# A change to a kernel

A Trainium2 kernel in Tile. Each change is traced through the code before it is run; then its result is given, and at the end why.

## The inputs

From the reference program:

~~~python
D_MODEL = 1024
BATCH = 1
SEQ = 256
DEPTH = 1
CHUNK = 64
Q_BLOCK = 128
N_HEADS = 8
Q_LORA = 256
KV_LORA = 128
QK_NOPE = 64
QK_ROPE = 32
V_HEAD = 64
QK_HEAD = QK_NOPE + QK_ROPE
ROPE_THETA = 10000.0
CONV_WIDTH = 512
CONV_K = 3
N_EXPERTS = 32
TOP_K = 4
D_EXPERT = 1024
SWIGLU_LIMIT = 7.0
SWIGLU_ALPHA = 1.702
MOE_BLOCK = 256
RMS_EPS = 1e-6
IN_SPLITS = (Q_LORA, KV_LORA, QK_ROPE, CONV_WIDTH, CONV_WIDTH, CONV_WIDTH, D_MODEL, D_MODEL)
IN_WIDTH = Q_LORA + KV_LORA + QK_ROPE + 3 * CONV_WIDTH + 2 * D_MODEL
kernel_name = 'hybrid_mla_shortconv_moe_adaln_block'
_drawn_inputs = setup_inputs
def setup_inputs(seed: int = 0) -> dict:
    key = jax.random.key(seed)
    ks = jax.random.split(key, 24)
    f32 = jnp.float32
    L, D = DEPTH, D_MODEL
    def nrm(k, shape, scale):
        return jax.random.normal(k, shape, f32) * scale
    x = jax.random.normal(ks[0], (BATCH, SEQ, D), f32)
    c = jax.random.normal(ks[1], (BATCH, D), f32)
    offsets = jax.random.randint(ks[2], (BATCH, 1), 0, 4096, dtype=jnp.int32)
    positions = offsets + jnp.arange(SEQ, dtype=jnp.int32)[None, :]
    return {
        'x': x,
        'c': c,
        'positions': positions,
        'w_ada': nrm(ks[3], (L, D, 6 * D), 0.5 * D ** -0.5),
        'b_ada': nrm(ks[4], (L, 6 * D), 0.01),
        'norm_mix_g': 1.0 + nrm(ks[5], (L, D), 0.05),
        'w_in': nrm(ks[6], (L, D, IN_WIDTH), D ** -0.5),
        'q_norm_g': 1.0 + nrm(ks[7], (L, Q_LORA), 0.05),
        'w_uq': nrm(ks[8], (L, Q_LORA, N_HEADS * QK_HEAD), Q_LORA ** -0.5),
        'kv_norm_g': 1.0 + nrm(ks[9], (L, KV_LORA), 0.05),
        'w_ukv': nrm(ks[10], (L, KV_LORA, N_HEADS * (QK_NOPE + V_HEAD)), KV_LORA ** -0.5),
        'w_up_attn': nrm(ks[11], (L, N_HEADS * V_HEAD, D), (N_HEADS * V_HEAD) ** -0.5),
        'conv_w': nrm(ks[12], (L, CONV_K, CONV_WIDTH), CONV_K ** -0.5),
        'w_up_conv': nrm(ks[13], (L, CONV_WIDTH, D), CONV_WIDTH ** -0.5),
        'w_o': nrm(ks[14], (L, D, D), D ** -0.5),
        'norm_ffn_g': 1.0 + nrm(ks[15], (L, D), 0.05),
        'router_w': nrm(ks[16], (L, D, N_EXPERTS), D ** -0.5),
        'router_b': nrm(ks[17], (L, N_EXPERTS), 0.01),
        'w_gu': nrm(ks[18], (L, N_EXPERTS, D, 2 * D_EXPERT), D ** -0.5),
        'b_gu': nrm(ks[19], (L, N_EXPERTS, 2 * D_EXPERT), 0.01),
        'w_down': nrm(ks[20], (L, N_EXPERTS, D_EXPERT, D), D_EXPERT ** -0.5),
        'b_down': nrm(ks[21], (L, N_EXPERTS, D), 0.01),
        'norm_final_g': 1.0 + nrm(ks[22], (D,), 0.05),
    }
def setup_inputs(seed=0):
    import zlib
    import numpy as np
    out = dict(_drawn_inputs(seed))
    spreads = {}
    factors = {'b_ada': 2.834,
     'q_norm_g': 8.0,
     'kv_norm_g': 7.693,
     'router_b': 18.072,
     'b_gu': 44.879,
     'b_down': 55.45,
     'norm_ffn_g': 3.156}
    for name, (base, spread) in spreads.items():
        noise = np.random.default_rng([zlib.crc32(name.encode()), seed]).standard_normal(out[name].shape)
        drawn = base * np.exp(spread * noise) if base else spread * noise
        out[name] = __import__('jax').numpy.asarray(drawn.astype(out[name].dtype))
    for name, factor in factors.items():
        out[name] = (out[name] * factor).astype(out[name].dtype)
    return out
~~~

## The kernel

This version passes the check below.

~~~python
import math
from contextlib import ExitStack
import concourse.bass as bass
import concourse.tile as tile
from concourse import mybir
from concourse.masks import make_identity
from concourse._compat import with_exitstack
F32 = mybir.dt.float32
F32R = mybir.dt.float32r
I32 = mybir.dt.int32
AF = mybir.ActivationFunctionType
ALU = mybir.AluOpType
AX = mybir.AxisListType
P = 128
D = 1024
T = 256
NT = 2
NQ = 8
H = 8
DN = 64
DR = 32
DQK = 96
DV = 64
QL = 256
KVL = 128
CW = 512
NE = 32
TOPK = 4
DE = 1024
CAP = 64
WIN = 4000
EPS = 1e-6
LIMIT = 7.0
ALPHA = 1.702
NEG = -1.0e30
MARK = 3.0e38
NSLOT = 20
INV_FREQ = [1.0, 0.5623413324356079, 0.3162277638912201, 0.17782793939113617, 0.10000000149011612,
            0.05623412877321243, 0.03162277862429619, 0.017782794311642647, 0.009999999776482582,
            0.005623413249850273, 0.003162277862429619, 0.0017782794311642647, 0.0010000000474974513,
            0.000562341301701963, 0.0003162277862429619, 0.00017782794020604342]
TWO_PI_1 = 6.28125
TWO_PI_2 = 0.0019350051879882812
TWO_PI_3 = 2 * math.pi - TWO_PI_1 - TWO_PI_2
ROUND = 12582912.0
PI_DN = 3.1415925
def ap_of(a, offset, dims):
    return bass.AP(tensor=a.tensor, offset=a.offset + offset, ap=dims)
@with_exitstack
def block_kernel(ctx, tc, x, c, positions, w_ada, b_ada, norm_mix_g, w_in, q_norm_g, w_uq, kv_norm_g,
                 w_ukv, w_up_attn, conv_w, w_up_conv, w_o, norm_ffn_g, router_w, router_b, w_gu, b_gu,
                 w_down, b_down, norm_final_g, out, dbg=None):
    nc = tc.nc
    V, S, G, TE = nc.vector, nc.scalar, nc.gpsimd, nc.tensor
    load = nc.sync.dma_start
    def show(name, t):
        if dbg is not None and name in dbg:
            nc.gpsimd.dma_start(dbg[name], t)
    keep = ctx.enter_context(tc.tile_pool(name="keep", bufs=1))
    slots = ctx.enter_context(tc.tile_pool(name="slots", bufs=NSLOT))
    mm = ctx.enter_context(tc.tile_pool(name="mm", bufs=4, space=bass.MemoryType.PSUM))
    ctx.enter_context(tc.manual_schedule())
    def slot(shape, name="wslot", dtype=F32):
        t = slots.tile([P, 2048], dtype, name=name, tag="wslot")
        n = 1
        for s in shape:
            n *= s
        t = t[:, :n]
        if len(shape) == 2:
            t = t.rearrange("p (a b) -> p a b", b=shape[1])
        elif len(shape) == 3:
            t = t.rearrange("p (a b c) -> p a b c", b=shape[1], c=shape[2])
        return t
    def mmt():
        return mm.tile([P, 512], F32, name="mm")
    cT = keep.tile([P, 8], F32, name="cT")
    S.dma_start(cT, c.rearrange("o (p j) -> p (o j)", j=8))
    def ada0_chunk(j):
        w = slot([2048])
        load(w, ap_of(w_ada, j * 6 * D, [[8 * 6 * D, P], [1, 2048]]))
        return w
    ada0 = [ada0_chunk(j) for j in range(4)]
    xs = slot([NT, D], "xs")
    load(xs, x.rearrange("o (i p) d -> p (o i) d", p=P))
    ada0 += [ada0_chunk(j) for j in range(4, 8)]
    pvec = keep.tile([32, P], F32, name="pvec")
    G.memset(pvec, 0.0)
    S.dma_start(pvec[0:8], norm_mix_g.rearrange("o (q p) -> (o q) p", p=P))
    S.dma_start(pvec[8:16], norm_ffn_g.rearrange("o (q p) -> (o q) p", p=P))
    S.dma_start(pvec[16:18], q_norm_g.rearrange("o (q p) -> (o q) p", p=P))
    S.dma_start(pvec[18:19], kv_norm_g)
    S.dma_start(pvec[19:31], conv_w.rearrange("o k (q p) -> (o k q) p", p=P))
    pos_i = keep.tile([NT, P], I32, name="pos_i")
    S.dma_start(pos_i, positions.rearrange("o (i p) -> (o i) p", p=P))
    rw = keep.tile([P, NQ, NE], F32, name="rw")
    rb = keep.tile([1, NE], F32, name="rb")
    bg2 = keep.tile([P, 2, 512], F32R, name="bg2")
    id2 = keep.tile([P, CAP], F32R, name="id2")
    ident = keep.tile([P, P], F32, name="ident")
    make_identity(nc, ident)
    ones = keep.tile([P, P], F32, name="ones")
    V.memset(ones, 1.0)
    tri_i = keep.tile([P, P], I32, name="tri_i")
    G.iota(tri_i, pattern=[[1, P]], base=0, channel_multiplier=-1)
    tri = keep.tile([P, P], F32, name="tri")
    V.tensor_scalar(tri, tri_i, 0.0, None, op0=ALU.is_gt)
    iota2 = keep.tile([P, 2, CAP], F32, name="iota2")
    G.iota(iota2, pattern=[[0, 2], [1, CAP]], base=1, channel_multiplier=0,
           allow_small_or_imprecise_dtypes=True)
    invf = keep.tile([P, DR], F32, name="invf")
    for n, f in enumerate(INV_FREQ):
        G.memset(invf[:, n:n + 17:16], f)
    def rsqrt_mean(dst, ss, n):
        width = dst.shape[-1]
        v = keep.tile([P, 8], F32, name="rs_v", bufs=2)[:, :width]
        u = keep.tile([P, 8], F32, name="rs_u", bufs=2)[:, :width]
        V.tensor_scalar(v, ss, 1.0 / n, EPS, op0=ALU.mult, op1=ALU.add)
        V.tensor_scalar(u.bitcast(I32), v.bitcast(I32), 1, None, op0=ALU.arith_shift_right)
        V.tensor_scalar(dst.bitcast(I32), u.bitcast(I32), -1.0, float(0x5f3759df), op0=ALU.mult, op1=ALU.add)
        for _ in range(3):
            V.tensor_mul(u, dst, dst)
            V.scalar_tensor_tensor(u, u, -0.5, v, op0=ALU.mult, op1=ALU.mult)
            V.scalar_tensor_tensor(dst, u, 1.5, dst, op0=ALU.add, op1=ALU.mult)
    a_col = keep.tile([P, 2, NQ], F32, name="a_col")
    sh_col = keep.tile([P, 2, NQ], F32, name="sh_col")
    gfx = keep.tile([P, 512], F32, name="gfx")
    rstd = keep.tile([P, NT], F32, name="rstd")
    wgt = keep.tile([P, NT, NE], F32, name="wgt")
    rk = keep.tile([P, NT, NE], F32, name="rk")
    flag = keep.tile([1, 2], I32, name="flag")
    wT = keep.tile([NE, T], F32, name="wT")
    pcol = keep.tile([P, 32], F32, name="pcol")
    def affine(dst, ps, n, j, k):
        if k % 2 == 0:
            S.activation(dst, ps, AF.Identity, bias=sh_col[:, n, j:j + 1], scale=a_col[:, n, j:j + 1])
        else:
            V.tensor_scalar(dst, ps, a_col[:, n, j:j + 1], sh_col[:, n, j:j + 1], op0=ALU.mult, op1=ALU.add)
    with tc.tile_pool(name="front", bufs=1) as fr, \
            tc.tile_pool(name="tp", bufs=4, space=bass.MemoryType.PSUM) as tpp:
        def tpt():
            return tpp.tile([P, 512], F32, name="tp")
        def ft(name, shape, bufs=1, tag=None, dtype=F32):
            return fr.tile(shape, dtype, name=name, tag=tag or name, bufs=bufs)
        brow = ft("brow", [P, 512], 2, "pT")
        G.memset(brow, 0.0)
        for b in range(4):
            S.dma_start(brow[32 * b:32 * b + 1, :], b_ada[:, b * 512:(b + 1) * 512])
        cact = keep.tile([P, 8], F32, name="cact")
        S.activation(cact, cT, AF.Sigmoid)
        V.tensor_mul(cact, cact, cT)
        pa = mmt()
        def ada0_mm(j):
            for b in range(4):
                TE.matmul(pa[32 * b:32 * b + 32, :], cact[:, j:j + 1].to_broadcast([P, 32]),
                          ada0[j][:, b * 512:(b + 1) * 512], start=(j == 0), stop=(j == 7),
                          skip_group_check=True)
        for j in range(4):
            ada0_mm(j)
        ss = keep.tile([P, NT], F32, name="ss")
        junk = ft("junk", [P, D], 1, "CT")
        for i in range(NT):
            S.activation(junk, xs[:, i, :], AF.Square, accum_out=ss[:, i:i + 1])
        r0 = keep.tile([P, NT], F32, name="r0")
        rsqrt_mean(r0, ss, D)
        xn = slot([NT, D], "xn")
        V.tensor_scalar(xn[:, 0, :], xs[:, 0, :], r0[:, 0:1], None, op0=ALU.mult)
        V.tensor_scalar(xn[:, 1, :], xs[:, 1, :], r0[:, 1:2], None, op0=ALU.mult)
        ppc = mmt()
        TE.transpose(ppc[:, :32], pvec, ident[:32, :32])
        V.tensor_copy(pcol, ppc[:, :32])
        pos_f = keep.tile([NT, P], F32, name="pos_f")
        V.tensor_copy(pos_f, pos_i)
        TE.transpose(ppc[:, 32:34], pos_f, ident[:NT, :NT])
        posc = keep.tile([P, NT], F32, name="posc")
        V.tensor_copy(posc, ppc[:, 32:34])
        gmix, gffn, qg, kvg = pcol[:, 0:8], pcol[:, 8:16], pcol[:, 16:18], pcol[:, 18:19]
        cw = pcol[:, 19:31].rearrange("p (k q) -> p k q", q=4)
        xps = []
        for q2 in range(4):
            p = tpt().rearrange("p (q t) -> p q t", t=T)
            xps.append(p)
            for q in range(2):
                for i in range(NT):
                    TE.transpose(p[:, q, i * P:(i + 1) * P],
                                 xn[:, i, (2 * q2 + q) * P:(2 * q2 + q + 1) * P], ident)
        ang = ft("ang", [P, NT, DR])
        for i in range(NT):
            V.tensor_scalar(ang[:, i, :], invf, posc[:, i:i + 1], None, op0=ALU.mult)
        cos = ft("cos", [P, NT, DR])
        sin = ft("sin", [P, NT, DR])
        for dst, shift in ((sin, 0.0), (cos, 0.25)):
            nr = ft("nr", [P, NT, DR])
            V.tensor_scalar(nr, ang, 1.0 / (2 * math.pi), shift, op0=ALU.mult, op1=ALU.add)
            V.tensor_scalar(nr, nr, ROUND, None, op0=ALU.add)
            V.tensor_scalar(nr, nr, -ROUND, None, op0=ALU.add)
            V.scalar_tensor_tensor(dst, nr, -TWO_PI_1, ang, op0=ALU.mult, op1=ALU.add)
            V.scalar_tensor_tensor(dst, nr, -TWO_PI_2, dst, op0=ALU.mult, op1=ALU.add)
            V.scalar_tensor_tensor(dst, nr, -TWO_PI_3, dst, op0=ALU.mult, op1=ALU.add)
            V.tensor_scalar(dst, dst, shift * 2 * math.pi, PI_DN, op0=ALU.add, op1=ALU.min)
            V.tensor_scalar(dst, dst, -PI_DN, None, op0=ALU.max)
            S.activation(dst, dst, AF.Sin)
        for j in range(4, 8):
            ada0_mm(j)
        arow = ft("arow", [P, 512], 1, "cuT")
        V.tensor_add(arow, brow, pa)
        pc = mmt()
        for q in range(4):
            TE.transpose(pc[:, q * P:(q + 1) * P], arow[:, q * P:(q + 1) * P], ident)
        pcv = pc.rearrange("p (q b r) -> p b q r", b=4, r=32)
        V.tensor_copy(sh_col[:, 0, :].rearrange("p (b q) -> p b q", q=4), pcv[:, 0:2, :, 0])
        V.tensor_scalar(a_col[:, 0, :].rearrange("p (b q) -> p b q", q=4), pcv[:, 2:4, :, 0], 1.0, None, op0=ALU.add)
        V.tensor_mul(a_col[:, 0, :], a_col[:, 0, :], gmix)
        def mul3(o, l, r, start, stop):
            TE.matmul(o, l[0], r[0], start=start, stop=False, skip_group_check=True)
            TE.matmul(o, l[0], r[1], start=False, stop=False, skip_group_check=True)
            TE.matmul(o, l[1], r[0], start=False, stop=stop, skip_group_check=True)
        def cut(pair, *idx):
            return [t[idx] for t in pair]
        lo_on = "GVGVGVGVGV" + "GGGG" + "GGGG" + "GVGV" + "GVGV"
        def split(raw, shape):
            hi = slot(shape, "whi", F32R)
            lo = slot(shape, "wlo", F32R)
            S.activation(hi, raw, AF.Copy)
            eng = V if lo_on[len(done)] == "V" else G
            eng.tensor_tensor(lo, raw, hi, op=ALU.subtract)
            return [hi, lo]
        def win_unit(c0, n, half):
            return [4, n], ap_of(w_in, half * 4 * P * WIN + c0, [[WIN, P], [P * WIN, 4], [1, n]])
        def mat_unit(m, k):
            return [2, D], m.rearrange("o (q p) d -> p (o q) d", p=P)[:, 2 * k:2 * k + 2, :]
        jobs = [win_unit(0, 416, h) for h in range(2)]
        jobs += [win_unit(928, 512, h) for h in range(2)]
        jobs += [win_unit(416, 512, 0), ([2, 768], w_uq.rearrange("o (q p) f -> p (o q) f", p=P)),
                 ([1024], w_ukv.rearrange("o p f -> (o p) f")), win_unit(416, 512, 1)]
        jobs += [win_unit(1440, 512, h) for h in range(2)]
        jobs += [win_unit(1952 + b * 512, 512, h) for b in range(4) for h in range(2)]
        jobs += [mat_unit(m, k) for m in (w_up_attn, w_up_conv) for k in range(2)]
        jobs += [mat_unit(w_o, k) for k in range(4)]
        raws, done, taken = [], [], [0]
        def fetch(n):
            while len(raws) < min(n, len(jobs)):
                shape, src = jobs[len(raws)]
                w = slot(shape)
                load(w, src)
                raws.append((w, shape))
        def ahead(n):
            fetch(n)
            while len(done) < min(n, len(jobs)):
                done.append(split(*raws[len(done)]))
        def unit(look=2, raw=1):
            k = taken[0]
            taken[0] += 1
            ahead(k + 1 + look)
            fetch(k + 1 + look + raw)
            u = done[k]
            done[k] = None
            return u
        ahead(1)
        hT = [slot([NQ, T], "hTh", F32R), slot([NQ, T], "hTl", F32R)]
        h32 = slot([NQ, T], "h32")
        for k in range(4):
            for q, eng in ((k, 1), (k + 4, 0)):
                affine(h32[:, q, :], xps[q // 2][:, q % 2, :], 0, q, eng)
        for half in range(2):
            hs_ = slice(4 * half, 4 * half + 4)
            S.activation(hT[0][:, hs_, :], h32[:, hs_, :], AF.Copy)
            V.tensor_sub(hT[1][:, hs_, :], h32[:, hs_, :], hT[0][:, hs_, :])
        S.dma_start(rw, router_w.rearrange("o (q p) e -> p (o q) e", p=P))
        S.dma_start(rb, router_b)
        ada_acc = {}
        def ada_start(g):
            a = ft("ada_acc", [P, D], 2)
            G.memset(a, 0.0)
            G.dma_start(a[0:1, :], b_ada[:, g * D:(g + 1) * D])
            ada_acc[g] = a
        ada_todo = [(g, jj) for g in (2, 3, 4, 5) for jj in range(4)]
        ada_raw = []
        def ada_fetch(n=1):
            for _ in range(n):
                if ada_todo:
                    g, jj = ada_todo.pop(0)
                    w = slot([2, D])
                    load(w, ap_of(w_ada, g * D + 2 * jj * 6 * D, [[8 * 6 * D, P], [6 * D, 2], [1, D]]))
                    ada_raw.append((g, jj, w))
        def ada_next(n=1, more=1):
            for _ in range(n):
                if ada_raw:
                    g, jj, w = ada_raw.pop(0)
                    if jj == 0:
                        ada_start(g)
                    a = ada_acc[g]
                    for j in range(2):
                        V.scalar_tensor_tensor(a, w[:, j, :], cact[:, 2 * jj + j:2 * jj + j + 1], a,
                                               op0=ALU.mult, op1=ALU.add)
            ada_fetch(more)
        def cols(acc):
            p = tpt()
            for q in range(NQ):
                TE.matmul(p[:, q:q + 1], acc[:, q * P:(q + 1) * P], ones[:, 0:1], start=True, stop=True)
            return p[:, :NQ]
        def rope(dst, src, i, nh):
            a = ft("ra", [P, 4, DR], 2)[:, :nh]
            b = ft("rb", [P, 4, DR], 2)[:, :nh]
            V.tensor_mul(a, src, cos[:, i:i + 1, :].to_broadcast([P, nh, DR]))
            V.tensor_mul(b, src, sin[:, i:i + 1, :].to_broadcast([P, nh, DR]))
            V.tensor_sub(dst[:, :, 0:16], a[:, :, 0:16], b[:, :, 16:32])
            V.tensor_add(dst[:, :, 16:32], b[:, :, 0:16], a[:, :, 16:32])
        def proj(u, ps, half, n):
            for i in range(NT):
                for q in range(4):
                    mul3(ps[i][:, :n], cut(hT, slice(None), 4 * half + q, slice(i * P, (i + 1) * P)),
                         cut(u, slice(None), q), half == 0 and q == 0, half == 1 and q == 3)
        def projT(u, ps, half):
            for m in range(4):
                for q in range(4):
                    mul3(ps[m // 2][:, m % 2, :], cut(u, slice(None), q, slice(m * P, (m + 1) * P)),
                         cut(hT, slice(None), 4 * half + q), half == 0 and q == 0 and m % 2 == 0,
                         half == 1 and q == 3)
        def two():
            return [mmt() for _ in range(2)]
        def twoT():
            return [mmt().rearrange("p (m t) -> p m t", t=T) for _ in range(2)]
        pl = two()
        u = unit()
        ada_fetch(2)
        proj(u, pl, 0, 416)
        proj(unit(), pl, 1, 416)
        qq = slot([NT, H, DQK], "qq")
        kk = slot([NT, H, DQK], "kk")
        vv = slot([NT, H, DV], "vv")
        lat = ft("lat", [P, NT, 384], 1, "cuT")
        junk = ft("junk2", [P, QL], 2, "pe0")
        ls = keep.tile([P, NT, 2], F32, name="ls")
        lr = keep.tile([P, NT, 2], F32, name="lr")
        kr = ft("kr", [P, NT, 1, DR])
        for i in range(NT):
            S.activation(junk[:, :QL], pl[i][:, :QL], AF.Square, accum_out=ls[:, i, 0:1])
            S.activation(junk[:, :KVL], pl[i][:, QL:384], AF.Square, scale=math.sqrt(2.0),
                         accum_out=ls[:, i, 1:2])
        rsqrt_mean(lr.rearrange("p a b -> p (a b)"), ls.rearrange("p a b -> p (a b)"), QL)
        for i in range(NT):
            S.activation(lat[:, i, :QL], pl[i][:, :QL], AF.Copy, scale=lr[:, i, 0:1])
            V.tensor_scalar(lat[:, i, QL:], pl[i][:, QL:384], lr[:, i, 1:2], None, op0=ALU.mult)
            rope(kr[:, i], pl[i][:, 384:416].rearrange("p (h r) -> p h r", h=1), i, 1)
            V.tensor_copy(kk[:, i, :, DN:], kr[:, i].to_broadcast([P, H, DR]))
        ada_next()
        pc_ = twoT()
        projT(unit(), pc_, 0)
        ada_next()
        projT(unit(), pc_, 1)
        ada_next()
        CT = ft("CT", [P, 4, T])
        for m2 in range(2):
            S.activation(CT[:, 2 * m2:2 * m2 + 2, :], pc_[m2], AF.Copy)
        pq = tpt().rearrange("p (q t) -> p q t", t=T)
        pk = tpt()
        for i in range(NT):
            for q in range(2):
                TE.transpose(pq[:, q, i * P:(i + 1) * P], lat[:, i, q * P:(q + 1) * P], ident)
            TE.transpose(pk[:, i * P:(i + 1) * P], lat[:, i, QL:], ident)
        qlT = [ft("qlTh", [P, 2, T], 2, "pe1", F32R), ft("qlTl", [P, 2, T], 2, "pe1", F32R)]
        kvT = [ft("kvTh", [P, T], 2, "pe0", F32R), ft("kvTl", [P, T], 2, "pe0", F32R)]
        for q in range(2):
            S.activation(qlT[0][:, q, :], pq[:, q, :], AF.Copy, scale=qg[:, q:q + 1])
            V.scalar_tensor_tensor(qlT[1][:, q, :], pq[:, q, :], qg[:, q:q + 1], qlT[0][:, q, :],
                                   op0=ALU.mult, op1=ALU.subtract)
        S.activation(kvT[0], pk[:, :T], AF.Copy, scale=kvg)
        V.scalar_tensor_tensor(kvT[1], pk[:, :T], kvg, kvT[0], op0=ALU.mult, op1=ALU.subtract)
        pu = twoT()
        projT(unit(), pu, 0)
        ada_next()
        wuq = unit()
        wukv = unit()
        for i in range(NT):
            ts_ = slice(i * P, (i + 1) * P)
            for hb in range(2):
                p = tpt()
                for q in range(2):
                    mul3(p[:, :384], cut(qlT, slice(None), q, ts_),
                         cut(wuq, slice(None), q, slice(hb * 384, (hb + 1) * 384)), q == 0, q == 1)
                pv = p[:, :384].rearrange("p (h r) -> p h r", r=DQK)
                S.activation(qq[:, i, 4 * hb:4 * hb + 4, :DN], pv[:, :, :DN], AF.Copy)
                rope(qq[:, i, 4 * hb:4 * hb + 4, DN:], pv[:, :, DN:], i, 4)
            for hb in range(2):
                p = tpt()
                mul3(p, cut(kvT, slice(None), ts_), cut(wukv, slice(None), slice(hb * 512, (hb + 1) * 512)),
                     True, True)
                pv = p.rearrange("p (h r) -> p h r", r=P)
                S.activation(kk[:, i, 4 * hb:4 * hb + 4, :DN], pv[:, :, :DN], AF.Copy)
                V.tensor_copy(vv[:, i, 4 * hb:4 * hb + 4, :], pv[:, :, DN:])
        projT(unit(), pu, 1)
        ada_next()
        cuT = ft("cuT", [P, 4, T + 2])
        G.memset(cuT[:, :, 0:2], 0.0)
        for m2 in range(2):
            V.tensor_mul(cuT[:, 2 * m2:2 * m2 + 2, 2:], CT[:, 2 * m2:2 * m2 + 2, :], pu[m2])
        zt = ft("zt", [P, 4, T], tag="CT")
        for m in range(4):
            V.tensor_scalar(zt[:, m, :], cuT[:, m, 2:], cw[:, 2, m:m + 1], None, op0=ALU.mult)
            for k in (1, 0):
                V.scalar_tensor_tensor(zt[:, m, :], cuT[:, m, k:k + T], cw[:, k, m:m + 1], zt[:, m, :],
                                       op0=ALU.mult, op1=ALU.add)
        qT = slot([H, T], "qT")
        kT = slot([H, T], "kT")
        def qkt(hp):
            for src, t in ((qq, qT), (kk, kT)):
                p = tpt().rearrange("p (h t) -> p h t", t=T)
                for h in range(2):
                    for i in range(NT):
                        TE.transpose(p[:DQK, h, i * P:(i + 1) * P], src[:, i, 2 * hp + h, :], ident)
                if src is qq:
                    S.activation(t[:DQK, 2 * hp:2 * hp + 2, :], p[:DQK], AF.Copy)
                else:
                    V.tensor_copy(t[:DQK, 2 * hp:2 * hp + 2, :], p[:DQK])
        scale = DQK ** -0.5
        def scores(hp):
            pr = []
            for i in range(NT):
                nk = (i + 1) * P
                p = tpt()[:, :2 * nk].rearrange("p (h k) -> p h k", k=nk)
                for h in range(2):
                    TE.matmul(p[:, h, :], qT[:DQK, 2 * hp + h, i * P:(i + 1) * P], kT[:DQK, 2 * hp + h, :nk],
                              start=True, stop=True)
                V.memset(p[0:64, :, nk - 64:], NEG)
                mx = keep.tile([P, 2], F32, name="mx", bufs=2)
                sm = keep.tile([P, 2], F32, name="sm", bufs=2)
                V.reduce_max(mx, p, axis=AX.X)
                V.tensor_scalar(mx, mx, -scale, None, op0=ALU.mult)
                pe = ft(f"pe{i}", [P, 2, nk], 2)
                for h in range(2):
                    S.activation(pe[:, h, :], p[:, h, :], AF.Exp, bias=mx[:, h:h + 1], scale=scale,
                                 accum_out=sm[:, h:h + 1])
                V.reciprocal(sm, sm)
                for h in range(2):
                    V.tensor_scalar(pe[:, h, :], pe[:, h, :], sm[:, h:h + 1], None, op0=ALU.mult)
                pr.append(pe)
            return pr
        def pv_t(pr):
            r = []
            for h in range(2):
                p = tpt()
                TE.transpose(p[:, 0:P], pr[0][:, h, :], ident)
                TE.transpose(p[:, P:2 * P], pr[1][:, h, :P], ident)
                TE.transpose(p[:, 2 * P:3 * P], pr[1][:, h, P:], ident)
                pT = ft("pT", [P, 3 * P], 2)
                if h:
                    S.activation(pT, p[:, :3 * P], AF.Copy)
                else:
                    V.tensor_copy(pT, p[:, :3 * P])
                r.append(pT)
            return r
        attn_s = slot([2, 4, T], "attnT", F32R)
        attnT = [attn_s[:, 0], attn_s[:, 1]]
        def pv_m(hp, pTs):
            po = tpt()
            for h in range(2):
                o = po[64 * h:64 * h + 64]
                TE.matmul(o[:, :T], vv[:, 0, 2 * hp + h, :], pTs[h][:, :T], start=True, stop=False,
                          skip_group_check=True)
                TE.matmul(o[:, P:T], vv[:, 1, 2 * hp + h, :], pTs[h][:, T:], start=False, stop=True,
                          skip_group_check=True)
            S.activation(attnT[0][:, hp, :], po[:, :T], AF.Copy)
            V.tensor_sub(attnT[1][:, hp, :], po[:, :T], attnT[0][:, hp, :])
        z_s = slot([2, 4, T], "zT", F32R)
        zT = [z_s[:, 0], z_s[:, 1]]
        sg = [None, None]
        pb = twoT()
        def b_done():
            for m2 in range(2):
                ms = slice(2 * m2, 2 * m2 + 2)
                V.tensor_mul(zt[:, ms, :], zt[:, ms, :], pb[m2])
                S.activation(zT[0][:, ms, :], zt[:, ms, :], AF.Copy)
                G.tensor_sub(zT[1][:, ms, :], zt[:, ms, :], zT[0][:, ms, :])
        gate_ps = {}
        def gate(k):
            b, half = divmod(k, 2)
            if half == 0:
                gate_ps[b] = two()
            if k % 4 == 0:
                sg[k // 4] = slot([NT, D], "sg")
            proj(unit(), gate_ps[b], half, 512)
            if half:
                for i in range(NT):
                    S.activation(sg[b // 2][:, i, (b % 2) * 512:(b % 2 + 1) * 512], gate_ps[b][i], AF.Sigmoid)
            if k >= 4:
                ada_next(2, 2)
        qkt(0)
        qkt(1)
        projT(unit(), pb, 0)
        ada_next()
        pr = scores(0)
        qkt(2)
        qkt(3)
        projT(unit(), pb, 1)
        b_done()
        ada_next()
        for hp in range(4):
            nx = scores(hp + 1) if hp < 3 else None
            pTs = pv_t(pr)
            gate(hp)
            pv_m(hp, pTs)
            pr = nx
            if hp == 1:
                gm_b = ft("gm_b", [P, D], 1, "CT")
                for h in range(2):
                    p = tpt()
                    TE.matmul(p, ones, ada_acc[2][:, h * 512:(h + 1) * 512], start=True, stop=True)
                    S.activation(gm_b[:, h * 512:(h + 1) * 512], p, AF.Copy)
        for k in range(4, 8):
            gate(k)
            if k == 5:
                pcs = cols(ada_acc[3])
                V.tensor_copy(sh_col[:, 1, :], pcs)
        ua = [unit(2), unit(2)]
        uc = [unit(0), unit(0)]
        def branch(i, src, us, s):
            for h in range(2):
                hs = slice(h * 512, (h + 1) * 512)
                p = mmt()
                for q in range(4):
                    mul3(p, cut(src, slice(None), q, slice(i * P, (i + 1) * P)),
                         cut(us[q // 2], slice(None), q % 2, hs), q == 0, q == 3)
                V.tensor_mul(s[:, i, hs], s[:, i, hs], p)
        def merge_t(i):
            for q2 in range(2):
                p = tpt().rearrange("p (q t) -> p q t", t=P)
                for q in range(4):
                    qq_ = 4 * q2 + q
                    TE.transpose(p[:, q, :], sg[0][:, i, qq_ * P:(qq_ + 1) * P], ident)
                ts_ = slice(i * P, (i + 1) * P)
                qs = slice(4 * q2, 4 * q2 + 4)
                S.activation(mT[0][:, qs, ts_], p, AF.Copy)
                V.tensor_sub(mT[1][:, qs, ts_], p, mT[0][:, qs, ts_])
        def merge(i):
            for h in range(2):
                hs = slice(h * 512, (h + 1) * 512)
                V.tensor_add(sg[0][:, i, hs], sg[0][:, i, hs], sg[1][:, i, hs])
        branch(0, attnT, ua, sg[0])
        ada_next()
        branch(0, zT, uc, sg[1])
        merge(0)
        branch(1, attnT, ua, sg[0])
        mT = [slot([NQ, T], "mTh", F32R), slot([NQ, T], "mTl", F32R)]
        merge_t(0)
        wo = [unit(0) for _ in range(2)]
        branch(1, zT, uc, sg[1])
        merge(1)
        wo += [unit(0) for _ in range(2)]
        ss1 = keep.tile([P, NT, 2], F32, name="ss1")
        def wo_mm(i, h):
            p = mmt()
            for q in range(NQ):
                mul3(p, cut(mT, slice(None), q, slice(i * P, (i + 1) * P)),
                     cut(wo[q // 2], slice(None), q % 2, slice(h * 512, (h + 1) * 512)), q == 0, q == NQ - 1)
            return p
        def x1_half(i, h, p):
            hs = slice(h * 512, (h + 1) * 512)
            jk = ft("jk", [P, 512], 2, "pT")
            V.tensor_mul(jk, p, gm_b[:, hs])
            V.tensor_add(xs[:, i, hs], xs[:, i, hs], jk)
            jk = ft("jk", [P, 512], 2, "pT")
            S.activation(jk, xs[:, i, hs], AF.Square, accum_out=ss1[:, i, h:h + 1])
        def x1_t(i, h):
            p = tpt().rearrange("p (q t) -> p q t", t=P)
            for q in range(4):
                TE.transpose(p[:, q, :], xs[:, i, (4 * h + q) * P:(4 * h + q + 1) * P], ident)
            t = ft("x1T", [P, 4, P], 2, "pe1")
            if h:
                V.tensor_copy(t, p)
            else:
                S.activation(t, p, AF.Copy)
            return t
        rwa = ft("rwa", [P, NQ, NE], 2, "pe0")
        cb = ft("cb", [P, NE])
        def bias_table():
            raw = slot([2, 512])
            rows = b_gu.rearrange("o e (q f) -> (o e q) f", f=512)
            for t in range(2):
                for k in range(2):
                    load(raw[64 * k:64 * k + 64, t, :], rows[64 * t:64 * t + 64, :])
            S.activation(bg2, raw, AF.Copy)
            G.tensor_tensor(bg2[64:], raw[64:], bg2[64:], op=ALU.subtract)
            for k in range(2):
                G.tensor_copy(id2[64 * k:64 * k + 64, :], ident[64 * k:64 * k + 64, 64 * k:64 * k + 64])
        lg = ft("lg", [P, NT, NE + 8])
        V.memset(lg[:, :, NE:], NEG)
        m8 = keep.tile([P, NT, 8], F32, name="m8")
        V.memset(m8, NEG)
        t8 = keep.tile([P, NT, 8], F32, name="t8")
        mk = ft("mk", [P, NT, NE + 8])
        msk = ft("msk", [P, NT, NE])
        ex = ft("ex", [P, NT, NE])
        den = keep.tile([P, NT], F32, name="den")
        lps = {}
        def logits(i, h, t):
            if h == 0:
                lps[i] = tpt()
            for q in range(4):
                TE.matmul(lps[i][:, :NE], t[:, q, :], rwa[:, 4 * h + q, :], start=(h == 0 and q == 0),
                          stop=(h == 1 and q == 3))
        def topk(i):
            V.scalar_tensor_tensor(lg[:, i, :NE], lps[i][:, :NE], rstd[:, i:i + 1], cb, op0=ALU.mult, op1=ALU.add)
            V.max(t8[:, i, :], lg[:, i, :NE])
            V.tensor_copy(m8[:, i, :TOPK], t8[:, i, :TOPK])
            V.match_replace(mk[:, i, :], m8[:, i, :], lg[:, i, :], MARK)
            V.tensor_scalar(msk[:, i, :], mk[:, i, :NE], MARK, None, op0=ALU.is_equal)
        def weights(i):
            nm = keep.tile([P, 1], F32, name="nm", bufs=2)
            V.tensor_scalar(nm, t8[:, i, 0:1], -1.0, None, op0=ALU.mult)
            S.activation(ex[:, i, :], lg[:, i, :NE], AF.Exp, bias=nm)
            V.scalar_tensor_tensor(ex[:, i, :], ex[:, i, :], 1.0, msk[:, i, :], op0=ALU.mult, op1=ALU.mult,
                                   accum_out=den[:, i:i + 1])
            V.reciprocal(den[:, i:i + 1], den[:, i:i + 1])
            V.tensor_scalar(wgt[:, i, :], ex[:, i, :], den[:, i:i + 1], None, op0=ALU.mult)
        def norm1(i):
            V.tensor_add(ss[:, i:i + 1], ss1[:, i, 0:1], ss1[:, i, 1:2])
            rsqrt_mean(rstd[:, i:i + 1], ss[:, i:i + 1], D)
        xn1 = [slot([NT, D], "xn1h", F32R), slot([NT, D], "xn1l", F32R)]
        def xn1_split(i):
            S.activation(xn1[0][:, i, :], xs[:, i, :], AF.Copy, scale=rstd[:, i:i + 1])
            V.scalar_tensor_tensor(xn1[1][:, i, :], xs[:, i, :], rstd[:, i:i + 1], xn1[0][:, i, :],
                                   op0=ALU.mult, op1=ALU.subtract)
        acc = [[None, None], [None, None]]
        def acc_start(i, h):
            acc[i][h] = mmt()
            TE.matmul(acc[i][h], ident, xs[:, i, h * 512:(h + 1) * 512], start=True, stop=False,
                      skip_group_check=True)
        p0 = wo_mm(0, 0)
        x1_half(0, 0, p0)
        merge_t(1)
        p1 = wo_mm(0, 1)
        x1_half(0, 1, p1)
        norm1(0)
        pcs = cols(ada_acc[4])
        V.scalar_tensor_tensor(a_col[:, 1, :], pcs, 1.0, gffn, op0=ALU.add, op1=ALU.mult)
        for q in range(NQ):
            G.tensor_scalar(rwa[:, q, :], rw[:, q, :], a_col[:, 1, q:q + 1], None, op0=ALU.mult)
        p = tpt()
        TE.matmul(p[:, :NE], ones[0:1, :], rb, start=True, stop=False)
        for q in range(NQ):
            TE.matmul(p[:, :NE], sh_col[:, 1, q:q + 1].to_broadcast([P, P]), rw[:, q, :], start=False,
                      stop=(q == NQ - 1))
        V.tensor_copy(cb, p[:, :NE])
        p2 = wo_mm(1, 0)
        t00 = x1_t(0, 0)
        t01 = x1_t(0, 1)
        x1_half(1, 0, p2)
        p3 = wo_mm(1, 1)
        x1_half(1, 1, p3)
        xn1_split(0)
        bias_table()
        logits(0, 0, t00)
        logits(0, 1, t01)
        topk(0)
        t10 = x1_t(1, 0)
        acc_start(0, 0)
        acc_start(0, 1)
        t11 = x1_t(1, 1)
        logits(1, 0, t10)
        norm1(1)
        logits(1, 1, t11)
        topk(1)
        prk = tpt().rearrange("p (a e) -> p a e", e=NE)
        TE.matmul(prk[:, 0, :], tri, msk[:, 0, :], start=True, stop=True)
        TE.matmul(prk[:, 1, :], ones, msk[:, 0, :], start=True, stop=False)
        TE.matmul(prk[:, 1, :], tri, msk[:, 1, :], start=False, stop=True)
        V.scalar_tensor_tensor(rk, prk[:, 0:2, :], 1.0, msk, op0=ALU.add, op1=ALU.mult)
        xn1_split(1)
        weights(0)
        weights(1)
        pn = tpt()
        TE.matmul(pn[:, :NE], ones, msk[:, 0, :], start=True, stop=False)
        TE.matmul(pn[:, :NE], ones, msk[:, 1, :], start=False, stop=True)
        cmax = keep.tile([1, 2], F32, name="cmax")
        V.reduce_max(cmax[:, 0:1], pn[0:1, :NE], axis=AX.X)
        V.tensor_copy(flag[:, 0:1], cmax[:, 0:1])
        show("lg", lg[:, :, :NE])
        show("wgt", wgt)
        show("rk", rk)
        show("x1", xs)
        def late_front():
            pw = tpt()
            for i in range(NT):
                TE.transpose(pw[:NE, i * P:(i + 1) * P], wgt[:, i, :], ident)
            V.tensor_copy(wT, pw[:NE, :T])
            p = tpt()
            for h in range(2):
                TE.matmul(p[64 * h:64 * h + 64, :], ones[:, :64], ada_acc[5][:, h * 512:(h + 1) * 512],
                          start=True, stop=True)
            S.activation(gfx, p, AF.Copy)
        late_front()
        acc_start(1, 0)
        acc_start(1, 1)
    mo = ctx.enter_context(tc.tile_pool(name="moe", bufs=2))
    pgu = ctx.enter_context(tc.tile_pool(name="pgu", bufs=1, space=bass.MemoryType.PSUM))
    pmi = ctx.enter_context(tc.tile_pool(name="pmi", bufs=2, space=bass.MemoryType.PSUM))
    def pmt():
        return pmi.tile([P, 512], F32, name="pm")
    def onehot(rks):
        oh = mo.tile([P, NT, 4, CAP], F32R, name="oh", bufs=1)
        for i in range(NT):
            for k in range(4):
                V.tensor_scalar(oh[:, i, k, :], iota2[:, 0, :], rks[k][:, i, :], None, op0=ALU.is_equal)
        return oh
    def gather(rks):
        oh = onehot(rks).rearrange("p i a b -> p i (a b)")
        hs = mo.tile([P, NQ, 4 * CAP], F32, name="hsel", bufs=1)
        for q2 in range(4):
            p = pmt().rearrange("p (q c) -> p q c", c=4 * CAP)
            for q in range(2):
                qs = slice((2 * q2 + q) * P, (2 * q2 + q + 1) * P)
                for i in range(NT):
                    for k in range(2):
                        TE.matmul(p[:, q, :], xn1[k][:, i, qs], oh[:, i, :], start=(i == 0 and k == 0),
                                  stop=(i == NT - 1 and k == 1))
            for q in range(2):
                affine(hs[:, 2 * q2 + q, :], p[:, q, :], 1, 2 * q2 + q, q2)
        return hs
    def spread(rks, ws):
        ow = mo.tile([P, NT, 2, CAP], F32, name="ow")
        p = pmt()
        for i in range(NT):
            for k in range(2):
                V.tensor_scalar(ow[:, i, k, :], iota2[:, 0, :], rks[k][:, i, :], ws[k][:, i, :],
                                op0=ALU.is_equal, op1=ALU.mult)
            TE.transpose(p[:, i * P:(i + 1) * P], ow[:, i].rearrange("p a b -> p (a b)"), ident)
        s2 = mo.tile([P, T], F32, name="s2")
        S.activation(s2, p[:, :T], AF.Copy)
        return s2
    def gate_up(hs, c0, bias, chunk):
        pg = pgu.tile([P, 2, 512], F32, name="pg")
        for n in range(2):
            bias(n, pg[:, n, :])
        for k in range(NQ):
            w = chunk(k)
            for n in range(2):
                for g in range(2):
                    f0 = n * DE + g * 512
                    TE.matmul(pg[64 * g:64 * g + 64, n, :], hs[:, k, c0:c0 + CAP], w[:, f0:f0 + 512],
                              start=False, stop=(k == NQ - 1), skip_group_check=True)
        return pg
    def act(pg):
        ga = mo.tile([P, 512], F32, name="ga", bufs=1)
        sgm = mo.tile([P, 512], F32, name="sgm", bufs=1)
        up = mo.tile([P, 512], F32, name="up", bufs=1)
        V.tensor_scalar(ga, pg[:, 0, :], LIMIT, None, op0=ALU.min)
        S.activation(sgm, ga, AF.Sigmoid, scale=ALPHA)
        V.tensor_scalar(up, pg[:, 1, :], LIMIT, -LIMIT, op0=ALU.min, op1=ALU.max)
        V.scalar_tensor_tensor(up, up, 1.0, ga, op0=ALU.add, op1=ALU.mult)
        V.tensor_mul(up, up, sgm)
        return up
    def down(a, chunk, yp, k2):
        p = pmt().rearrange("p (q c) -> p q c", c=P)
        for q in range(4):
            TE.transpose(p[:, q, :], a[:, q * P:(q + 1) * P], ident)
        aT = mo.tile([P, 4, P], F32, name="aT", bufs=1)
        V.tensor_copy(aT, p)
        py = pmt()
        for k in range(4):
            w = chunk(k)
            for q in range(2):
                g, qa = divmod(2 * k + q, 4)
                for h in range(2):
                    TE.matmul(py[64 * h:64 * h + 64, :], aT[:, qa, 64 * g:64 * g + 64],
                              w[:, q, h * 512:(h + 1) * 512], start=(k == 0 and q == 0),
                              stop=(k == 3 and q == 1), skip_group_check=True)
        for h in range(2):
            hp = slice(64 * h, 64 * h + 64)
            V.tensor_mul(yp[64 * k2:64 * k2 + 64, h * 512:(h + 1) * 512], gfx[hp, :], py[hp, :])
    def scatter(s2, yp, n=P):
        for i in range(NT):
            for h in range(2):
                TE.matmul(acc[i][h], s2[:n, i * P:(i + 1) * P], yp[:n, h * 512:(h + 1) * 512],
                          start=False, stop=False, skip_group_check=True)
    gu_v = w_gu.rearrange("o e (q p) f -> p (o e) q f", p=P)
    dn_v = w_down.rearrange("o e (k q p) d -> p (o e) k q d", q=2, p=P)
    def gu_chunk(e, q):
        w = slot([2048])
        load(w, gu_v[:, e, q, :])
        return w
    def dn_chunk(e, k):
        w = slot([2, D])
        load(w, dn_v[:, e, k])
        return w
    def ecol(t, e):
        return t[:, :, e:e + 1]
    bdn = mo.tile([NE, D], F32, name="bdn", tag="gfin", bufs=1)
    G.dma_start(bdn, b_down.rearrange("o e d -> (o e) d"))
    def quad(e):
        return gather([ecol(rk, e + k) for k in range(4)])
    def beyond():
        cur = keep.tile([P, 1], F32, name="cur")
        lane = keep.tile([P, NE], F32, name="lane")
        V.memset(cur, 0.0)
        G.iota(lane, pattern=[[1, NE]], base=0, channel_multiplier=0, allow_small_or_imprecise_dtypes=True)
        at = keep.tile([P, NE], F32, name="at")
        pick = keep.tile([P, NE], F32, name="pick")
        we = keep.tile([P, NT, 1], F32, name="we")
        re = keep.tile([P, 5, NT, 1], F32, name="re")
        reg = nc.values_load(flag[0:1, 0:1], min_val=0, max_val=T)
        with tc.If(reg > CAP):
            with tc.For_i(0, NE, 1) as e:
                row = slot([2, 2, 512], "row")
                load(row[0:1], b_gu[:, bass.ds(e, 1), :].rearrange("o a (n g f) -> (o a) n g f", n=2, f=512))
                wg = []
                for q in range(NQ):
                    w = slot([2048])
                    load(w, w_gu[:, bass.ds(e, 1)].rearrange("o a (q p) f -> p (o a q) f", p=P)[:, q, :])
                    wg.append(w)
                wd = []
                for k in range(4):
                    w = slot([2, D])
                    load(w, w_down[:, bass.ds(e, 1)].rearrange("o a (k p) d -> p (o a k) d", p=P)[:, 2 * k:2 * k + 2, :])
                    wd.append(w)
                V.tensor_scalar(at, lane, cur, None, op0=ALU.is_equal)
                V.tensor_scalar(cur, cur, 1.0, None, op0=ALU.add)
                for i in range(NT):
                    V.scalar_tensor_tensor(pick, at, 1.0, rk[:, i, :], op0=ALU.mult, op1=ALU.mult,
                                           accum_out=re[:, 0, i, :])
                    V.scalar_tensor_tensor(pick, at, 1.0, wgt[:, i, :], op0=ALU.mult, op1=ALU.mult,
                                           accum_out=we[:, i, :])
                for b in range(1, 5):
                    V.tensor_scalar(re[:, b], re[:, 0], -float(b * CAP), None, op0=ALU.add)
                rks = [re[:, b] for b in range(1, 5)]
                hb = gather(rks)
                def bias_row(n, o):
                    for g in range(2):
                        TE.matmul(o[64 * g:64 * g + 64, :], ones[0:1, :64], row[0:1, n, g, :], start=True,
                                  stop=False, skip_group_check=True)
                for b in range(3):
                    if b % 2 == 0:
                        s2 = spread(rks[b:b + 2], [we, we])
                        yp = mo.tile([P, D], F32, name="yp", bufs=1)
                    a = act(gate_up(hb, CAP * b, bias_row, lambda q: wg[q]))
                    down(a, lambda k: wd[k], yp, b % 2)
                    if b == 1:
                        scatter(s2, yp)
                scatter(s2, yp, CAP)
    hs = quad(0)
    pend = None
    for e in range(NE):
        sel = mo.tile([P, 4, CAP], F32R, name="sel")
        r0 = 4 * (e % 16)
        G.tensor_copy(sel, id2[:, r0:r0 + 4][:, :, None].to_broadcast([P, 4, CAP]))
        def bias(n, o):
            TE.matmul(o, sel[:, 2 * n:2 * n + 2, :].rearrange("p g c -> p (g c)"), bg2[:, e // 16, :],
                      start=True, stop=False, skip_group_check=True)
        pg = gate_up(hs, CAP * (e % 4), bias, lambda q: gu_chunk(e, q))
        if e == 0:
            for h in range(2):
                p = pmt()
                TE.matmul(p[:NE, :], ones[64 * h:64 * h + 1, :NE], gfx[64 * h:64 * h + 1, :], start=True, stop=True)
                V.tensor_mul(bdn[:, h * 512:(h + 1) * 512], bdn[:, h * 512:(h + 1) * 512], p[:NE, :])
            for i in range(NT):
                for h in range(2):
                    TE.matmul(acc[i][h], wT[:, i * P:(i + 1) * P], bdn[:, h * 512:(h + 1) * 512],
                              start=False, stop=False, skip_group_check=True)
        if e == 2:
            gfin_b = mo.tile([P, D], F32, name="gfin_b", tag="gfin", bufs=1)
            G.dma_start(gfin_b[0:1, :], norm_final_g.rearrange("(o d) -> o d", o=1))
            for h in range(2):
                p = pmt()
                TE.matmul(p, ones[0:1, :], gfin_b[0:1, h * 512:(h + 1) * 512], start=True, stop=True)
                S.activation(gfin_b[:, h * 512:(h + 1) * 512], p, AF.Copy)
        a = act(pg)
        if e % 2 == 0:
            if pend is not None:
                scatter(*pend)
            s2 = spread([ecol(rk, e), ecol(rk, e + 1)], [ecol(wgt, e), ecol(wgt, e + 1)])
            yp = mo.tile([P, D], F32, name="yp", bufs=1)
        if e % 4 == 3 and e != 3 and e + 1 < NE:
            hs = quad(e + 1)
        down(a, lambda k: dn_chunk(e, k), yp, e % 2)
        if e % 2:
            pend = (s2, yp)
        if e == 3:
            scatter(*pend)
            pend = None
            beyond()
            hs = quad(e + 1)
    scatter(*pend)
    ssf = keep.tile([P, NT, 2], F32, name="ssf")
    rf = keep.tile([P, NT], F32, name="rf")
    for i in range(NT):
        for h in range(2):
            sq = mo.tile([P, 512], F32, name="sgm", bufs=1)
            S.activation(sq, acc[i][h], AF.Square, accum_out=ssf[:, i, h:h + 1])
    for i in range(NT):
        V.tensor_add(ss[:, i:i + 1], ssf[:, i, 0:1], ssf[:, i, 1:2])
        rsqrt_mean(rf[:, i:i + 1], ss[:, i:i + 1], D)
        o = slot([D], "o")
        for h in range(2):
            hsl = slice(h * 512, (h + 1) * 512)
            V.scalar_tensor_tensor(o[:, hsl], acc[i][h], rf[:, i:i + 1], gfin_b[:, hsl],
                                   op0=ALU.mult, op1=ALU.mult)
        load(out.rearrange("o (i p) d -> p (o i) d", p=P)[:, i, :], o)
_INS = ['x', 'c', 'positions', 'w_ada', 'b_ada', 'norm_mix_g', 'w_in', 'q_norm_g', 'w_uq', 'kv_norm_g',
        'w_ukv', 'w_up_attn', 'conv_w', 'w_up_conv', 'w_o', 'norm_ffn_g', 'router_w', 'router_b', 'w_gu',
        'b_gu', 'w_down', 'b_down', 'norm_final_g']
def kernel(**inputs):
    import numpy as np
    import concourse.bacc as bacc
    from concourse.bass_utils import run_bass_kernel_spmd
    nc = bacc.Bacc("TRN2", target_bir_lowering=False, num_devices=1)
    arrays, args = {}, []
    for name in _INS:
        a = np.ascontiguousarray(inputs[name])
        arrays[f"in_{name}"] = a
        args.append(nc.dram_tensor(f"in_{name}", a.shape, mybir.dt.from_np(a.dtype), kind="ExternalInput").ap())
    out = nc.dram_tensor("out_0", (1, T, D), F32, kind="ExternalOutput").ap()
    with tile.TileContext(nc) as tc:
        block_kernel(tc, *args, out)
    r = run_bass_kernel_spmd(nc, [arrays], core_ids=[0])
    return r.results[0]["out_0"]
~~~

## The check

Each version is built for the chip and then run in the instruction-level simulator with its race detector on. The run must end, and the outputs must be finite and agree with the reference within bounds. A version can fail by a data race, a semaphore race, a deadlock, NaN or inf, wrong values, a read of memory that it has not written, or a refusal by the build. The simulator fills memory that was never written with NaN and refuses most reads of bytes that still belong to an earlier tile. Tile gives a tile its slot at its first write; tiles of one tag take their slots in the order in which the code first writes them, while other ready work may be reordered; a deadlock over slots is found when the kernel is built. The race detector takes semaphore waits and drains, with what follows from them, as order. Queue order serves between TensorE's matmuls and transposes, except in the row-tile case below; on another engine it does not order a compute instruction's write after an earlier compute instruction's read, whatever the distance. It also counts as data races, when nothing orders them, two engines on one PSUM bank and 32-partition quadrant, reads included; two matmuls from different row tiles of one tiling mode into one bank and quadrant; and two Pool instructions in which different Q7 cores both read or both write the same 16 partitions, the cores being counted from each operand's start partition. A wait on an engine's compute instruction covers its earlier compute instructions. Most reads of SBUF or PSUM bytes last written under another tensor's name are refused, padding included.

## Change 1, to the kernel above

~~~diff
--- before.py
+++ after.py
@@ -774,14 +774,21 @@
                           start=False, stop=False, skip_group_check=True)
     gu_v = w_gu.rearrange("o e (q p) f -> p (o e) q f", p=P)
     dn_v = w_down.rearrange("o e (k q p) d -> p (o e) k q d", q=2, p=P)
-    def gu_chunk(e, q):
-        w = slot([2048])
-        load(w, gu_v[:, e, q, :])
-        return w
-    def dn_chunk(e, k):
-        w = slot([2, D])
-        load(w, dn_v[:, e, k])
-        return w
+    gone, here = [0], []
+    def prefetch(n):
+        while len(here) < n and gone[0] < 12 * NE:
+            e, k = divmod(gone[0], 12)
+            gone[0] += 1
+            if k < NQ:
+                w = slot([2048])
+                load(w, gu_v[:, e, k, :])
+            else:
+                w = slot([2, D])
+                load(w, dn_v[:, e, k - NQ])
+            here.append(w)
+    def chunk(k):
+        prefetch(1)
+        return here.pop(0)
     def ecol(t, e):
         return t[:, :, e:e + 1]
     bdn = mo.tile([NE, D], F32, name="bdn", tag="gfin", bufs=1)
@@ -802,16 +809,16 @@
             with tc.For_i(0, NE, 1) as e:
                 row = slot([2, 2, 512], "row")
                 load(row[0:1], b_gu[:, bass.ds(e, 1), :].rearrange("o a (n g f) -> (o a) n g f", n=2, f=512))
-                wg = []
-                for q in range(NQ):
+                gu_e = w_gu[:, bass.ds(e, 1)].rearrange("o a (q p) f -> p (o a q) f", p=P)
+                dn_e = w_down[:, bass.ds(e, 1)].rearrange("o a (k p) d -> p (o a k) d", p=P)
+                def gu_in(q):
                     w = slot([2048])
-                    load(w, w_gu[:, bass.ds(e, 1)].rearrange("o a (q p) f -> p (o a q) f", p=P)[:, q, :])
-                    wg.append(w)
-                wd = []
-                for k in range(4):
+                    load(w, gu_e[:, q, :])
+                    return w
+                def dn_in(k):
                     w = slot([2, D])
-                    load(w, w_down[:, bass.ds(e, 1)].rearrange("o a (k p) d -> p (o a k) d", p=P)[:, 2 * k:2 * k + 2, :])
-                    wd.append(w)
+                    load(w, dn_e[:, 2 * k:2 * k + 2, :])
+                    return w
                 V.tensor_scalar(at, lane, cur, None, op0=ALU.is_equal)
                 V.tensor_scalar(cur, cur, 1.0, None, op0=ALU.add)
                 for i in range(NT):
@@ -831,8 +838,8 @@
                     if b % 2 == 0:
                         s2 = spread(rks[b:b + 2], [we, we])
                         yp = mo.tile([P, D], F32, name="yp", bufs=1)
-                    a = act(gate_up(hb, CAP * b, bias_row, lambda q: wg[q]))
-                    down(a, lambda k: wd[k], yp, b % 2)
+                    a = act(gate_up(hb, CAP * b, bias_row, gu_in))
+                    down(a, dn_in, yp, b % 2)
                     if b == 1:
                         scatter(s2, yp)
                 scatter(s2, yp, CAP)
@@ -845,7 +852,7 @@
         def bias(n, o):
             TE.matmul(o, sel[:, 2 * n:2 * n + 2, :].rearrange("p g c -> p (g c)"), bg2[:, e // 16, :],
                       start=True, stop=False, skip_group_check=True)
-        pg = gate_up(hs, CAP * (e % 4), bias, lambda q: gu_chunk(e, q))
+        pg = gate_up(hs, CAP * (e % 4), bias, chunk)
         if e == 0:
             for h in range(2):
                 p = pmt()
@@ -870,12 +877,13 @@
             yp = mo.tile([P, D], F32, name="yp", bufs=1)
         if e % 4 == 3 and e != 3 and e + 1 < NE:
             hs = quad(e + 1)
-        down(a, lambda k: dn_chunk(e, k), yp, e % 2)
+        down(a, chunk, yp, e % 2)
         if e % 2:
             pend = (s2, yp)
         if e == 3:
             scatter(*pend)
             pend = None
+            prefetch(NSLOT - 7)
             beyond()
             hs = quad(e + 1)
     scatter(*pend)
~~~

### Trace

1. Hunks in order.
 (a) `gu_chunk`/`dn_chunk` become `prefetch(n)` and `chunk(k)`, with counter `gone[0]` and FIFO `here`; tag "wslot" (20 slots), `gu_v`, `dn_v`.
 (b) In `beyond`, lists `wg` and `wd` become `gu_in(q)` and `dn_in(k)`, which allocate and load on each call; same tag.
 (c) The three-block loop passes `gu_in` and `dn_in`.
 (d) `gate_up` of the main loop takes `chunk`.
 (e) `down` takes `chunk`; at `e == 3`, `prefetch(NSLOT - 7)` runs before `beyond()`.
 No pool, PSUM tile or shape is added.

2. Does the FIFO hand each caller the right weights? `divmod(gone[0], 12)` gives expert and step: steps 0..7 are `gu_v[:, e, k, :]`, steps 8..11 are `dn_v[:, e, k - NQ]`. A main-loop expert calls `chunk` eight times in `gate_up` (`for k in range(NQ)`) and then four times in `down` (`for k in range(4)`). At e=0, `prefetch(1)` finds `here` empty and loads (0,0), and `here.pop(0)` returns it; the last call of e=0 takes `gone[0]=11`, which is (0,11), the down piece 3. `chunk` ignores its argument, so order is everything: `spread`, `quad` and `scatter` between the two calls never call `chunk`, and `beyond` uses its own loaders. The streams stay aligned.

3. Shapes in that stream: gate-up pieces are `slot([2048])`, indexed `w[:, f0:f0 + 512]` with f0 at most 1536; down pieces are `slot([2, D])`, indexed `w[:, q, h * 512:...]`. With alignment from step 2, each consumer receives its own rank. No index exceeds its tile.

4. The prefetch at e=3. After e=3, 48 pieces have been taken, so `gone[0]=48` and `here` is empty. `prefetch(13)` loads items 48..60: (4,0) through (4,11) and (5,0). During e=4, `prefetch(1)` sees a non-empty list and loads nothing, twelve pops follow; e=5 pops (5,0), then loads item 61, which is (5,1). At e=31 the last load is item 383, (31,11), and `gone[0]` becomes 384 = 12·32. The pop always has an element.

5. Can the thirteen held tiles starve the pool? Long-lived slots at that point: `xs` was last read by `acc_start(1, 1)` in the front, and the projection weights, `sg`, `mT` and `raw` of `bias_table` end before the MoE loop. `xn1` has two tiles, still read by `gather`. So 20 − 2 = 18 can serve, of which the last few still hold e=3's pieces until its matmuls finish. The 13 loads wait on matmuls that stand earlier on TensorE and need no later load. After them 20 − 2 − 13 = 5 remain.

6. Does a ring order of slots spoil that count? In the printed code, `xn1` stays live while hundreds of later "wslot" tiles are written, so slots must come from a free set; a ring of 20 would have stopped at the twentieth successor. The held tiles therefore do not block the five others.

7. The loop body by hand. `row` is written first and takes one of five, leaving four. Block b=0: `gate_up` calls `gu_in(0)` to `gu_in(7)`; pieces 0..3 fill the four slots, piece 4 waits until piece 0's four matmuls are done. Those matmuls need the bias matmul reading `row` (loaded), `hb` from `gather` (reads `xn1` and `oh`) and piece 0: all earlier. Then `down` draws four through the same slots; its transposes need `act`, which needs only earlier matmuls. Blocks 1 and 2 repeat, 36 loads in all. `row` is last read by the b=2 bias, so it is freed before the next trip's `row`. No wait points forwards.

8. Could the loads on the sync queue block one another? The queue carries 13 prefetch loads, then `row`, then 36 loads per trip, in the order in which the consumers read them. The prefetched tiles are read only after `beyond`, and nothing inside the loop waits for those readers. The next trip's `row` needs a slot from the loop's own five. The cycle that would need the prefetched readers to finish inside the loop does not exist.

9. Does reloading per block change values? Formerly `wg[q]` was shared by three blocks; now `gu_e[:, q, :]` is the same rearranged view with the same `bass.ds(e, 1)`, and `dn_e[:, 2 * k:2 * k + 2, :]` likewise. The closures are called inside the same trip, so `e` is that trip's register. Same bytes, read three times from read-only DRAM.

10. Reuse hazard: piece 4 overwrites piece 0's slot by DMA after TensorE read it. The DMA sits on another queue, so it needs a semaphore from those matmuls; Tile tracks each tile's accessors and produces the release and wait. The Trainium skill states that a DMA's data is landed only at the full 16 increment, and the matmul's wait on its own load is generated by the same tracking.

11. Loads in flight at the branch: prefetch DMAs may be outstanding when `tc.If(reg > CAP)` and the loop begin, which the old code scarcely had. Their tiles are not touched in the body, whether the branch is taken or not, so no bytes collide; their readers come afterwards in `gate_up` and `down` for e=4 and in `gate_up` for e=5. The loop's back edge drains and barriers before resetting semaphores, and Tile owns all of these counts. No printed line sets a semaphore by hand.

12. Never-written bytes: every prefetched tile is fully written, 2048 columns on 128 partitions, before its reader; `row` is written and read on row 0 only. Operands are unchanged in dtype and memory. SBUF size is unchanged, since `NSLOT` stays 20.

13. Weighing: no value, slot or ordering fault was met. The riskiest new access is the held prefetch across the conditional loop; five free slots against a body that needs `row` plus at least one streaming piece closes the starvation question, and `here.pop(0)` in stream order closes the value question. What remains is the handling of in-flight DMA counts across the loop, which is Tile's. The forecast is a pass.

Verdict before the run: it passes the check (chance of passing: 84 in 100).

### Result

The version deadlocked.

~~~text
DeadlockException: Deadlock detected!
Tile row_2502 (needed by I-2489, BassTileConditionalBlock from kernel.py::808) is waiting for a slot of tag 'wslot' of pool 'slots' (bufs=20); only 15 of that tag's slots are held (by wslot_2441, wslot_2443, wslot_2445, wslot_2447, wslot_2449, wslot_2451, wslot_2453, wslot_2455, wslot_2457, wslot_2459, wslot_2461, wslot_2463, wslot_2465, xn1h_1643, xn1l_1644), but this control-flow block can't start until as many are free as its body uses.
If the tiles on a line above must be live at the same time, raise bufs= for their tag or give some of them another tag.
  line 919, in kernel: with tile.TileContext(nc) as tc:
~~~

## Trying a fix

The message says that the conditional block, first needing `row_2502`, cannot start until as many "wslot" slots are free as its body uses. Fifteen are held: thirteen by `prefetch(NSLOT - 7)`, two by `xn1`. Five of 20 are free. The change made `gu_in` and `dn_in` call `slot` each time: one `row` plus 3 * (8 + 4) = 37 tiles per trip, where the old body had 13. Step 7 let them recycle through four slots, but the block reserves its use before starting. The exact reserve is not printed; it exceeds five. The old 13 would not fit either. A repair must bound the body at five while keeping the prefetch. Four tiles allocated once per trip, rewritten by both loaders, plus `row`, make five. This is the only control-flow block.

~~~diff
--- before.py
+++ after.py
@@ -812,10 +812,11 @@
                 gu_e = w_gu[:, bass.ds(e, 1)].rearrange("o a (q p) f -> p (o a q) f", p=P)
                 dn_e = w_down[:, bass.ds(e, 1)].rearrange("o a (k p) d -> p (o a k) d", p=P)
+                ring = [slot([2048]) for _ in range(4)]
                 def gu_in(q):
-                    w = slot([2048])
+                    w = ring[q % 4]
                     load(w, gu_e[:, q, :])
                     return w
                 def dn_in(k):
-                    w = slot([2, D])
+                    w = ring[k].rearrange("p (a b) -> p a b", b=D)
                     load(w, dn_e[:, 2 * k:2 * k + 2, :])
                     return w
~~~

The body now names five "wslot" tiles, `row` and four in `ring`, so 2 + 13 + 5 = 20 fits exactly. Each rewrite covers all 2048 columns and must wait for the matmuls that read the previous piece; Tile tracks those accesses. SBUF size is unchanged. The risks are the zero margin, should the block reserve more than its distinct tiles, and a fault in repeated DMA writes that the build failure hid. A pass is likely. Chance of passing: 85 in 100.

The patched version passed the check.

The run confirms that 2 held tiles, 13 prefetched ones and a body of `row` plus four `ring` tiles build and pass; the patched version was not run on a chip. It cures the fault and keeps the prefetch and per-block reloading. It leaves no spare slot and limits the body to four pieces at a time. "This is the only control-flow block" overlooks the nested `tc.For_i`, which the same patch covers. How the reserve is counted was not shown. It is not simply the number of tiles created: a trip calls `pmt` twelve times (four in `gather`, two in `spread`, six in `down`), `pmi` has two slots, and the version still builds.

## Why change 1 failed

The deciding rule is in the message: a control-flow block "can't start until as many are free as its body uses". Here the later experts' readers stand behind the block, so waiting for them could never free a slot. Before the change, the just-in-time `gu_chunk` and `dn_chunk` held nothing across the block: 13 body tiles and the two of `xn1` made 15 of 20.

On a chip. The build stops while the instructions are being ordered, so no program exists and nothing reaches a chip.

The trace in hindsight. Step 7 ran the body as a stream: "pieces 0..3 fill the four slots, piece 4 waits until piece 0's four matmuls are done", ending "No wait points forwards". Nothing checked whether the block needs its slots beforehand, although it is scheduled as one unit. Setting the calls of `slot` inside the `with` against step 5's five free slots would have raised that question.

Step 8 repeats the error: "The cycle that would need the prefetched readers to finish inside the loop does not exist". The readers need not finish inside the loop; the block waits before its start for slots that those readers, standing behind it, would free. Step 13 closes starvation with the same assumption, "`row` plus at least one streaming piece". Step 5's arithmetic holds, and the patched version runs on exactly those five slots.

To carry over. When a change holds pool tiles across a `tc.If` block, or adds `slot` calls inside one, ask how many slots of that tag the body uses, and compare that with the slots free at its start, with tiles still to be read after the block counted as held. A body may create more tiles than its tag has slots, as with `pmt`, but do not assume that it will recycle within only the slots that tiles held across the block leave free. If the distinct tiles of that tag in the body are no more than the free slots, as with `row` and `ring`, the question does not rest on recycling.
